# A change to a kernel

A Trainium2 kernel in raw Bass. Each change is traced through the code before it is run; then its result is given, and at the end why.

## The inputs

From the reference program:

~~~python
D_MODEL = 1024
BATCH = 1
SEQ = 512
DEPTH = 1
CTX_LEN = 256
GRID_W = 64
D_MIX = D_MODEL
D_ATTN = D_MIX // 2
D_CONV = D_MIX - D_ATTN
HEAD_DIM = 64
N_Q_HEADS = D_ATTN // HEAD_DIM
N_KV_HEADS = 2
GROUP = N_Q_HEADS // N_KV_HEADS
ROPE_AXIS_DIM = HEAD_DIM // 2
ROPE_THETA = 10000.0
Q_BLOCK = 128
CONV_WIDTH = 31
CONV_PAD = (CONV_WIDTH - 1) // 2
EPS = 1e-6
Q_LO, Q_HI = 0, D_ATTN
K_LO, K_HI = Q_HI, Q_HI + N_KV_HEADS * HEAD_DIM
V_LO, V_HI = K_HI, K_HI + N_KV_HEADS * HEAD_DIM
ZA_LO, ZA_HI = V_HI, V_HI + D_ATTN
GLU_LO, GLU_HI = ZA_HI, ZA_HI + 2 * D_CONV
ZC_LO, ZC_HI = GLU_HI, GLU_HI + D_CONV
D_IN = ZC_HI
N_MIXERS = 2
MIX_WIDTH = 3 * D_MODEL // 4
MEM_WIDTH = D_MODEL - MIX_WIDTH
MEM_HEADS = 4
MEM_HEAD_DIM = MEM_WIDTH // MEM_HEADS
MEM_TOKENS = 256
RWKV_HEADS = MIX_WIDTH // HEAD_DIM
DECAY_LORA = 64
ICLR_LORA = 64
GATE_LORA = 128
RWKV_COLS = 3 * MIX_WIDTH + DECAY_LORA + ICLR_LORA + GATE_LORA
RWKV_IN = RWKV_COLS + MEM_WIDTH
D_FF = 4 * D_MODEL
def setup_inputs(seed=0):
    out = dict(first_inputs(seed))
    for name, value in second_inputs(seed + 1).items():
        if name != "x":
            out[name + "_2"] = value
    return out
def setup_inputs(seed=0):
    import zlib
    import numpy as np
    out = dict(_drawn_inputs(seed))
    spreads = {}
    factors = {'ctx': 3.117,
     'b_mod': 2.964,
     'q_norm_w': 8.0,
     'k_norm_w': 8.0,
     'conv_b': 7.034,
     'conv_ln_w': 3.613,
     'conv_ln_b': 8.0,
     'b_pw': 5.864,
     'mem_norm_g_2': 8.0,
     'mem_q_norm_g_2': 8.0,
     'mem_k_norm_g_2': 8.0,
     'rw_w2_2': 4.837,
     'rw_a0_2': 3.578,
     'rw_k_k_2': 11.239,
     'rw_lnx_g_2': 11.696,
     'rw_lnx_b_2': 55.264,
     'norm_ffn_g_2': 3.637,
     'rw_r_k_2': 3.107}
    for name, (base, spread) in spreads.items():
        noise = np.random.default_rng([zlib.crc32(name.encode()), seed]).standard_normal(out[name].shape)
        drawn = base * np.exp(spread * noise) if base else spread * noise
        out[name] = jnp.asarray(drawn.astype(out[name].dtype))
    for name, factor in factors.items():
        out[name] = (out[name] * factor).astype(out[name].dtype)
    return out
~~~

## The kernel

This version passes the check below. Parts that the changes do not touch are left out, as marked.

~~~python
from contextlib import ExitStack
import numpy as np
import concourse.bass as bass
from concourse import mybir
F32 = mybir.dt.float32
F32R = mybir.dt.float32r
ALU = mybir.AluOpType
ACT = mybir.ActivationFunctionType
AX = mybir.AxisListType.X
P = 128
D = 1024
DK = D // P
# ... lines 13 to 15 left out
DH = 64
# ... lines 17 to 24 left out
C = 64
NC = S // C
G = 4
PARITIES = 2
HEADS = 2
LEVELS = (2, 4, 8, 16, 32)
# ... lines 31 to 135 left out
OWN_BUFFERS = 6
# ... lines 137 to 142 left out
def beside_chain(p, x):
    return f"{x}_{p + 2}" if p + 2 < NP else {"k": "qm0", "r": "qm1"}[x]
def norm_late(p):
    return 0 <= p < NP - 2
def beside_level(p, b):
    n = LEVELS.index(b)
    if p + 1 == NP:
        return {0: [f"gm_{p - 1}"], 1: [f"gv_{p - 1}"], 3: [f"gg_{p - 1}"]}.get(n, []), []
    ahead = {1: [f"v_{p + 1}"], 2: [f"gg_{p - 1}"] * (p > 0), 3: [f"gv_{p - 1}"] * (p > 0),
             4: [f"w_{p + 2}", f"A_{p + 2}"] * (p + 2 < NP)}.get(n, [])
    behind = {0: [f"gm_{p - 1}"] * (p > 0), 2: [f"mv_{p}"], 3: [f"bon_{p + 1}"], 4: [beside_chain(p, "k")]}.get(n, [])
    return ahead, behind
QZ_BLOCKS = [f"q{j}" for j in range(NQ)] + [f"zc{i}" for i in range(CK)] + [f"za{j}" for j in range(NQ)]
CTX_TILE = 5
def split_beside(n):
    if n < OWN_BUFFERS + 2:
        return {1: [OWN_BUFFERS], 2: [OWN_BUFFERS + 1], 5: [OWN_BUFFERS + 2], 6: [OWN_BUFFERS + 3]}.get(n, [])
    return [n + 2] * (n + 2 < len(IN_BLOCKS))
def psum_order():
# ... lines 162 to 205 left out
    for u in range(STEPS + VALUE_LAG):
# ... lines 207 to 210 left out
        for h in range(2):
            if 0 <= t < STEPS:
                for x in range(2):
                    o.append((f"pt{t}_{h}_{x}", 1, TURN_BANKS.get((t, h), (4, 5))[x]))
# ... lines 215 to 226 left out
    def aside(*names):
        for n in names:
            o.append((n, 1, side_banks[0][side[0] % len(side_banks[0])]))
            side[0] += 1
    side_banks = [(4, 5)]
    def memory_unit(i):
        if i < MUNITS:
            aside(*(f"e{i}_{h}" for h in range(HEADS)))
        if 0 <= i - MAHEAD < MUNITS:
            aside(f"et{i - MAHEAD}")
# ... lines 237 to 239 left out
    add(*(f"{x}_0" for x in "kwAr"), "vmem", "v_0", "kks_0", "bon_0", *(f"{x}_1" for x in "wAkr"), "kks_1")
    for p in range(NP):
# ... lines 242 to 247 left out
        for n, b in enumerate(LEVELS):
# ... lines 249 to 252 left out
            ahead, behind = beside_level(p, b)
            aside(*ahead)
            if final:
                if n in MU_AMID:
                    memory_unit(MU_AMID[n])
                if b == LEVELS[2]:
                    aside(f"mv_{p}")
            o.extend(update)
            aside(*behind)
            if final and n in MU_BEHIND:
                memory_unit(MU_BEHIND[n])
        o.extend((f"wu_{p}_{h}", 1, h) for h in range(HEADS))
        if final:
            memory_unit(MU_SOLVE)
# ... lines 267 to 272 left out
        for n in CHAIN:
            aside(*(beside_chain(p, x) for x, lo, hi in BESIDE_CHAIN[n - 1] if lo == 0 and not final))
# ... lines 275 to 281 left out
        if p + 2 < NP:
            aside(f"kks_{p + 2}")
        elif not final:
            aside("hs9")
# ... lines 286 to 295 left out
def tiles(name):
# ... lines 297 to 299 left out
    if kind in ("xf", "mv", "wu", "h", "yh") and name.count("_") >= 1 or kind.startswith("y") and kind[1:].isdigit():
# ... lines 301 to 305 left out
    last, fulls, frees, at, plan = [None] * 8, [0] * 8, [0] * 8, 0, {}
# ... lines 307 to 310 left out
        before = []
# ... lines 312 to 317 left out
        at = here + n
    return plan
def last_product(block):
# ... lines 321 to 324 left out
    return {"k": "kc", "v": "v_lo", "pw0": "pw1",
            "pw1": "pw3"}.get(block, block)
def build(nc, small, tables, xT, ctxT, memT, weights, saved, outT):
    plan = psum_plan()
    with ExitStack() as ctx:
# ... lines 330 to 340 left out
        def sem(name):
            return ctx.enter_context(nc.semaphore(name))
# ... lines 343 to 363 left out
        psum = ctx.enter_context(nc.psum_tensor("psum", [P, 8 * S], F32))
# ... lines 365 to 377 left out
        at = 16 * S
# ... lines 379 to 395 left out
        at = 0
# ... lines 397 to 407 left out
        half = at
        TM, TAM, WU = (region(half + i * 2 * S, G, HEADS, 2 * C) for i in range(3))
        at = half + 6 * S
        XX_AT = at
        XX = region(at, 2, S); at += 2 * S
        NT, Y, TK, TV, MAK, MRK = (region(at + i * S, NC, C) for i in range(6)); at += 6 * S
# ... lines 414 to 418 left out
        XT, XN = (heads_first(XX[:, i, :].rearrange("p (n t) -> p n t", t=C)) for i in range(2))
        NT, Y, MAK, MRK = map(heads_first, (NT, Y, MAK, MRK))
        TK, TV = map(pairs_first, (TK, TV))
# ... lines 422 to 439 left out
        CATL = over("mixed_low", "work", half, P, DK, S)
# ... lines 441 to 462 left out
        assert half + DK * S <= 2 * FH_TILES * S and 2 * FH_TILES * S + 4 * D <= WORKW
# ... lines 464 to 478 left out
        def rows(half):
            return slice(half * DH, (half + 1) * DH)
# ... lines 481 to 484 left out
        def by_parity(name):
            return bank(name).rearrange("p (q n) -> p q n", q=PARITIES)
# ... lines 487 to 510 left out
        q_ready, k_ready = sem("q_ready"), sem("k_ready")
        q_high, q_low, k_high, k_low = map(sem, ("queries_high_ready", "queries_low_ready", "keys_high_ready", "keys_low_ready"))
        zeroed = sem("zeroed")
        filler_ready = sem("filler_zeroed")
# ... lines 515 to 520 stand in the diff
        ctx_scaled, ctx_summed = sem("ctx_scaled"), sem("ctx_squares_summed")
        mem_sq, mem_summed, mem_normed = sem("memory_squares"), sem("memory_squares_summed"), sem("memory_normed")
        memory_weights_in, low_rank_in = sem("memory_weights_in"), sem("low_rank_weights_in")
        x_pair_in = [sem(f"x_pair_in{j}") for j in range(DK // 2)]
# ... lines 525 to 545 left out
        def bank(name, w=None, rows=slice(0, P)):
            b, n = plan[name][:2]
            return psum[rows, b * S:b * S + (w or n * S)]
        def bank_on(name):
            return psum[:, plan[name][0] * S:8 * S]
        def is_full(name):
            return full[plan[name][0]], plan[name][2]
        def is_free(name):
            return free[plan[name][0]], plan[name][3]
# ... lines 555 to 560 left out
        def split_used(q):
            name = SPLIT[q]
            if not name.startswith("down"):
                return is_full({"k": "kx", "v": "vx"}.get(name, name))
# ... lines 565 to 569 left out
        def full_inc(ins, name):
            ins.then_inc(full[plan[name][0]], 1)
        def free_inc(ins, name):
            ins.then_inc(free[plan[name][0]], 1)
# ... lines 574 to 580 left out
        for n, (name, frees, _) in enumerate(sigmoids):
# ... lines 582 to 647 left out
        def _(pe):
            order = iter(psum_order())
            def take(name, w=None, rows=slice(0, P)):
                assert next(order)[0] == name, name
                for before in plan[name][4]:
                    pe.wait_ge(*is_free(before))
                return bank(name, w, rows)
# ... lines 655 to 658 left out
            def sum_over(name, src, n, w, each=None):
                out = take(name, w)
                for k in range(n):
                    if each:
                        pe.wait_ge(each[0], each[1] + k)
                    last = pe.matmul(out, tab("ones"), src(k), start=k == 0, stop=k == n - 1)
                full_inc(last, name)
            def project(block_name, name, src, w=S, each=None):
                wt = loaded(block_name)
                out = take(name, w)
                for k in range(DK):
                    if each:
                        pe.wait_ge(each[0], each[1] + k)
                    last = pe.matmul(out, wt[:, k * P:(k + 1) * P], src(k), start=k == 0, stop=k == DK - 1)
# ... lines 673 to 685 left out
            def in_product(block_name, name, each=None):
                full_inc(split_product(block_name, take(name), lambda k: UH[:, k, :], lambda k: UL[:, k, :],
                                       each=each), name)
            def one(name, stationary, moving, w=S):
                full_inc(pe.matmul(take(name, w), stationary, moving, start=True, stop=True), name)
# ... lines 691 to 715 left out
            outs = {}
# ... lines 717 to 921 left out
            for m in range(DK):
# ... lines 923 to 925 left out
                full_inc(split_product(f"out{m}", take(f"out{m}"), lambda k: OUTH[:, k, :], lambda k: OUTL[k][:],
                                       order=OUT_ORDER, each=gated_tile if m == 0 else None), f"out{m}")
            def memory_keys(i, lo, hi):
                if lo == 0:
                    outs[i] = take(f"kmem{i}", SM)
                for k in range(lo, hi):
                    last = pe.matmul(outs[i], MEMW[:, i, k * P:(k + 1) * P], MEM[:, k, :], start=k == 0, stop=k == DK - 1)
                if hi == DK:
                    full_inc(last, f"kmem{i}")
            def memory_values(lo, hi):
                if lo == 0:
                    outs["vmem"] = take("vmem")
                for n in range(lo, hi):
                    t, k = divmod(n, DK)
                    last = pe.matmul(outs["vmem"][:, t * SM:(t + 1) * SM], MEM[:, k, t * P:(t + 1) * P],
# ... lines 941 to 955 left out
            for x in ("wdad", "gd"):
                full_inc(split_product(x, take(x), lambda k: UHX[:, k, :], lambda k: UL[:, k, :],
                                       each=pair_tile if x == "wdad" else None), x)
                head_sums(6 if x == "wdad" else 7, SM)
            def memory_unit(i):
# ... lines 961 to 972 left out
                if 0 <= v < MUNITS:
                    j, qt = v // MTILES, v % MTILES
                    if qt == 0:
                        outs["mo"] = take(f"mo{j}")
                    pe.wait_ge(*is_free(f"et{v}"))
                    for t in range(MT):
                        for h in range(HEADS):
                            last = pe.matmul(outs["mo"][rows(h), qt * P:(qt + 1) * P],
# ... lines 981 to 985 left out
            def project_part(name, lo, hi):
                x = name[0]
                if lo == 0:
                    outs[x] = take(name)
                last = split_product(name, outs[x], lambda k: UHX[:, k, :], lambda k: UL[:, k, :], order=range(lo, hi),
# ... lines 991 to 997 left out
            def rounded_sum(name, high, low):
                out = take(name)
# ... lines 1000 to 1008 left out
            def bonus_sum(p):
                if p < 1:
                    pe.wait_ge(bonus_in, p + 1)
                    one(f"bon_{p}", tab("heads"), T2)
                else:
                    pe.wait_ge(bonus_low, p)
                    rounded_sum(f"bon_{p}", BOH, BOL)
            def gn_mean(p):
                if norm_late(p):
                    pe.wait_ge(mean_low, p + 1)
                    rounded_sum(f"gm_{p}", NORMH, MEANL)
                    return
                pe.wait_ge(*is_free(f"yh_{p}"))
                one(f"gm_{p}", tab("heads"), CAT[:, p, :])
# ... lines 1023 to 1031 left out
            def turn_pairs(name, src):
                out = take(name).rearrange("p (c n) -> p c n", c=G)
                for c in range(G):
                    last = pe.transpose(out[:, c, :], src[:, 2 * c:2 * c + 2, :], tab("ident"))
                full_inc(last, name)
            QH = [(q, h) for q in range(PARITIES) for h in range(HEADS)]
            def flipped_products(p):
                a, b = AR[p % 2][:, 0], B[p % 2]
                take(f"nf_{p}")
# ... lines 1041 to 1048 left out
            def key_products(name, p, x):
                take(name)
# ... lines 1051 to 1057 left out
            def times_inverse_both(p, b):
                names = [f"y{b}_{p}_{h}" for h in range(HEADS)]
                outs = [take(name, G * C).rearrange("p (c t) -> p c t", c=G) for name in names]
                for c in range(G):
                    for q in range(PARITIES):
                        for h in range(HEADS):
                            ins = pe.matmul(outs[h][rows(q ^ h), c, :], NT[rows(1 - q), h, c, :],
# ... lines 1065 to 1067 left out
            def times_inverse(name, h):
                out = take(name, G * C).rearrange("p (c t) -> p c t", c=G)
                for c in range(G):
                    for q in range(PARITIES):
# ... lines 1072 to 1075 left out
            def inverse_update(name, h):
                take(name)
                out = bank(name).rearrange("p (k c t) -> p k c t", k=2, t=C)
                for c in range(G):
                    for q in range(PARITIES):
                        for k in range(2):
                            if k == 0:
                                ins = pe.matmul(out[rows(q), 0, c, :], Y[rows(q), h, c, :], XT[rows(q), h, c, :],
                                                start=True, stop=True)
                            else:
                                ins = pe.matmul(out[rows(1 - q), 1, c, :], XT[rows(q), h, c, :], Y[rows(q), h, c, :],
# ... lines 1087 to 1089 left out
            def last_update(name, h):
                out = take(name, G * C).rearrange("p (c t) -> p c t", c=G)
                for c in range(G):
                    for q in range(PARITIES):
                        ins = pe.matmul(out[rows(q), c, :], Y[rows(q), h, c, :], XT[rows(q), h, c, :],
                                        start=True, stop=True)
                        if c == G - 1:
                            full_inc(ins, name)
            def masked_values(p):
                pe.wait_ge(*is_free(f"ka_{p}"))
# ... lines 1100 to 1119 stand in the diff
                for c in range(G):
                    for q, h in QH:
                        ins = pe.matmul(out[rows(h), q, c, :], WU[rows(q), c, h, 0:C], TM[rows(q), c, h, :],
                                        start=True, stop=True)
                        if c == G - 1:
                            full_inc(ins, f"gr_{p}")
            def two_terms(name, first, second):
                take(name)
# ... lines 1128 to 1143 left out
            def next_state(p, n):
                out = take(f"h_{p}_{n}", C)
# ... lines 1146 to 1161 left out
            for p in range(NP):
# ... lines 1163 to 1169 left out
                for x, src in (("ta", AR[p % 2][:, 0]), ("tb", B[p % 2]), ("tk", KD[p % 2]), ("tv", v3)):
                    if x == "tv":
                        pe.wait_ge(*is_free(f"v_{p}"))
                    turn_pairs(f"{x}_{p}", src)
                prev = None
                for b in LEVELS:
# ... lines 1176 to 1184 left out
                    if p == NP - 1:
# ... lines 1186 to 1191 left out
                        memory_unit(MU_AMID.get(LEVELS.index(b)))
# ... lines 1193 to 1209 left out
                    if p == NP - 1:
                        memory_unit(MU_BEHIND.get(LEVELS.index(b)))
                    else:
# ... lines 1213 to 1219 left out
                            bonus_sum(p + 1)
                        if b == LEVELS[-1]:
                            project_part(beside_chain(p, "k"), 0, 2)
                    prev = b
                for h in range(HEADS):
# ... lines 1225 to 1231 stand in the diff
                else:
                    memory_unit(MU_SOLVE)
                for h in range(HEADS):
                    pe.wait_ge(*is_free(f"wu_{p}_{h}"))
# ... lines 1236 to 1240 left out
                two_terms(f"f_{p}", (lambda q, c, h: TM[rows(q), c, h, 0:C], lambda q, c, h: WU[rows(q), c, h, C:2 * C]),
                          (lambda q, c, h: TK[rows(q), c, h, :], lambda q, c, h: TV[rows(q), c, h, :]))
                pe.wait_ge(*is_free(f"ka_{p}"))
                two_terms(f"yu_{p}", (lambda q, c, h: WU[rows(q), c, h, C:2 * C], lambda q, c, h: TM[rows(q), c, h, C:2 * C]),
                          (lambda q, c, h: TV[rows(q), c, h, :], lambda q, c, h: MRK[rows(q), h, c, :]))
                for n in CHAIN:
# ... lines 1247 to 1249 left out
                    elif n > CHAIN[0]:
                        for x, lo, hi in BESIDE_CHAIN[n - 1]:
                            project_part(beside_chain(p, x), lo, hi)
# ... lines 1253 to 1258 left out
                    if n == CHAIN[1]:
                        pe.wait_ge(zeroed, 3)
                        pe.wait_ge(*is_free(f"gr_{p}"))
                        yh = take(f"yh_{p}")
# ... lines 1263 to 1276 left out
            def mixed_part(m, lo, hi):
                out = bank(f"mix{m}") if lo else take(f"mix{m}")
# ... lines 1279 to 1295 left out
            for h in range(HALVES):
                for m in range(h * FH_TILES, (h + 1) * FH_TILES):
                    full_inc(split_product(f"up{m}", take(f"up{m}"), lambda k: UH[:, k, :], lambda k: UL[:, k, :],
# ... lines 1299 to 1302 left out
                for m in range(DK):
                    out = take(f"down{h}_{m}")
# ... lines 1305 to 1314 left out
        def _(act):
# ... lines 1316 to 1320 left out
            def rms(name, out, w, scale, eps, done):
                act.wait_ge(*is_full(name))
                free_inc(act.activation(out, bank(name, w), ACT.Ln, bias=eps, scale=scale), name)
                act.wait_ge(*is_free(name))
                act.activation(out, out, ACT.Exp, scale=-0.5).then_inc(done, 1)
            def sigmoid(name, src, out=None, bias=0.0, scale=-1.0, rows=slice(0, P)):
                sigmoid_start(name, src, bias, scale, rows)
                sigmoid_end(name, out, rows)
            def sigmoid_start(name, src, bias=0.0, scale=-1.0, rows=slice(0, P)):
# ... lines 1330 to 1332 left out
                act.activation(SG[rows, n % 2, :], src, ACT.Exp, bias=bias, scale=scale).then_inc(exp_done[0], 1)
# ... lines 1334 to 1342 left out
            def head_squares(name, w=S, weight=None, rot_before=None):
# ... lines 1344 to 1346 left out
                if weight is not None:
                    if rot_before is not None:
                        act.wait_ge(*is_free(rot_before))
                    free_inc(act.activation(QW[:, 0:w], bank(name, w), ACT.Copy, scale=weight), name)
            def head_rstd(name, w=S):
                n = head_at[name]
# ... lines 1353 to 1358 stand in the diff
            act.preload_act_table_set("natural_log_exp_and_others")
            act.wait_ge(small_in, 16)
            act.activation(SILU_E, cols("cc", 0, 2 * DK), ACT.Exp, scale=-1.0).then_inc(c_exp, 1)
            act.wait_ge(c_den, 1)
# ... lines 1363 to 1367 left out
            def weights_high(q):
# ... lines 1369 to 1382 left out
                act.activation(wsplit(q)[0], room_of(b), ACT.Copy).then_inc(w_high, 1)
            def modulated_rows(k):
# ... lines 1385 to 1388 left out
                copy_out(f"m{k}", MODROW[:, k % 2 * P:(k % 2 + 1) * P], P)
# ... lines 1390 to 1409 left out
            def first_taps(i):
# ... lines 1411 to 1415 left out
                act.activation(CTS[i % 2], GLU[:, i, 1:1 + S], ACT.Copy, scale=w[1]).then_inc(conv_begun, 1)
            for n, x in enumerate(IN_BLOCKS):
# ... lines 1418 to 1438 left out
                if x == "v":
                    copy_out("vx", RS[:, 0, :])
                    flat = VT.rearrange("p a b -> p (a b)")
                if x == "q0":
                    copy_out("v_hi", flat[:, SC:SKEYS], S)
# ... lines 1444 to 1449 left out
                if x == "q1":
                    act.wait_ge(*is_free("kc"))
                    act.activation(KH[:], KTT, ACT.Copy).then_inc(k_high, 1)
                if SPLIT_AT["q0"] + 1 < n <= SPLIT_AT["q0"] + 1 + NQ:
                    j = n - SPLIT_AT["q0"] - 2
                    act.wait_ge(q_ready, j + 1)
                    act.activation(QHI[:, j, :], QD[:, j, :], ACT.Copy).then_inc(q_high, 1)
# ... lines 1457 to 1459 left out
            def exp_scores(i, out, name, w):
                free_inc(act.activation(out, bank(name, w), ACT.Exp,
                                        bias=NEGMAX[:, i % 4:i % 4 + 1],
                                        accum_out=ROWSUM[:, i % 4:i % 4 + 1]), name)
            def exp_pair(u, h):
                i = 2 * u + h
                act.wait_ge(negmax, i + 1)
                if i >= PROBS:
                    before = i - PROBS
                    act.wait_ge(*is_full(f"pt{before // 2}_{before % 2}_1"))
                exp_scores(i, PR[i % PROBS], f"s{u}_{h}", SKEYS)
            def turned_out(t, h):
                for x in range(2):
                    copy_out(f"pt{t}_{h}_{x}", PT[:, (2 * t + h) % TURNED, x * TURN_HALF * P:(x + 1) * TURN_HALF * P],
                             TURN_HALF * P)
            act.wait_ge(q_low, NQ)
            for u in range(STEPS + TURN_LAG):
# ... lines 1477 to 1484 left out
                if u == 2:
                    copy_out("v_lo", flat[:, 0:SC], SC)
                    copy_out("gate_m", MODROW)
# ... lines 1488 to 1499 left out
            for k in OUT_ORDER:
# ... lines 1501 to 1503 left out
                act.activation(OUTH[:, k, :], CAT[:, k, :], ACT.Copy).then_inc(out_high, 1)
# ... lines 1505 to 1518 left out
            for k in range(DK):
                act.wait_ge(normed, 1 + k)
                act.activation(UHX[:, k, :], U[:, k, :], ACT.Copy).then_inc(u_high, 1)
# ... lines 1522 to 1524 left out
            def shift_start(name, n, out):
                act.wait_ge(*is_full(name))
                act.activation(out, bank(name), ACT.Copy, scale=MU1[:, n:n + 1]).then_inc(partial, 1)
# ... lines 1528 to 1537 left out
            def memory_unit(i):
# ... lines 1539 to 1546 left out
                if 0 <= i - MAHEAD < MUNITS:
                    copy_out(f"et{i - MAHEAD}", MPT[(i - MAHEAD) % 2], HEADS * SM)
            def values_out(p):
                copy_out(f"yu_{p}", CAT[:, p, :].rearrange("p (c q t) -> p q c t", c=G, q=PARITIES),
                         src=by_parity(f"yu_{p}")[:, :, 0:G * C].rearrange("p q (c t) -> p q c t", c=G))
# ... lines 1552 to 1556 left out
            def pair_inputs(p):
# ... lines 1558 to 1574 left out
                else:
                    link(act.activation(HS[:, 0, :], K0, ACT.Square, scale=col("k_k", p)))
                    act.activation(KKH[:], HS[:, 0, :], ACT.Copy).then_inc(kk_high, 1)
# ... lines 1578 to 1583 left out
            def pair_values(p):
                if p:
                    act.wait_ge(*is_full(f"tv_{p - 1}"))
                    act.wait_ge(*is_free(f"bon_{p - 1}"))
                shift_start(f"v_{p}", MU_PAIR + 3 * p + 2, V0)
            def bonus_rounded(p):
                act.wait_ge(bonus_in, p + 1)
                act.wait_ge(*is_full(f"bon_{p - 1}"))
                act.activation(BOH[:], T2, ACT.Copy).then_inc(bonus_high, 1)
            def mean_rounded(p):
# ... lines 1594 to 1596 left out
                act.activation(NORMH[:], CAT[:, p, :], ACT.Copy).then_inc(mean_high, 1)
            def gate_out(p):
# ... lines 1599 to 1601 left out
                free_inc(act.activation(GG, bank(f"gg_{p}"), ACT.Copy), f"gg_{p}")
            def gn_squares(p):
                act.wait_ge(*is_free(f"gm_{p}"))
                if norm_late(p):
                    link(act.activation(HS[:, 1, :], CAT[:, p, :], ACT.Square))
                    act.activation(NORMH[:], HS[:, 1, :], ACT.Copy).then_inc(norm_high, 1)
# ... lines 1608 to 1611 left out
            def mixed_high(k):
                act.activation(CATH[:, k, :], CAT[:, k, :], ACT.Copy).then_inc(cat_high, 1)
# ... lines 1614 to 1619 left out
            copy_out("vmem", VMEM.rearrange("p a b -> p (a b)"))
            key_norm(1)
            act.activation(HEADS_R[:], tab("heads"), ACT.Copy).then_inc(heads_rounded, 1)
            for p in range(NP):
# ... lines 1624 to 1626 left out
                    act.wait_ge(*is_full(f"yu_{p - 1}"))
                for x, out in (("ta", TAM[:, :, :, 0:C]), ("tb", TM[:, :, :, 0:C]), ("tk", TK), ("tv", TV)):
                    copy_out(f"{x}_{p}", out, src=bank(f"{x}_{p}").rearrange("p (c h t) -> p c h t", c=G, h=HEADS))
                if p and p + 1 < NP:
# ... lines 1631 to 1638 stand in the diff
                        gn_rstd(p - 1)
                    if norm_late(p - 1) and b == LEVELS[2]:
                        gate_out(p - 1)
# ... lines 1642 to 1649 stand in the diff
                            for n in range(NP - 2):
                                if norm_late(n):
                                    act.wait_ge(gated, n + 1)
# ... lines 1653 to 1655 left out
                        memory_unit(MU_BEHIND.get(LEVELS.index(b)))
                    if p + 1 < NP and b == LEVELS[1]:
                        bonus_rounded(p + 1)
                        pair_values(p + 1)
                if p + 2 < NP:
                    pair_start(p + 2)
# ... lines 1662 to 1669 stand in the diff
                    if p == NP - 1:
                        memory_unit(MU_SOLVE)
                    values_out(p)
# ... lines 1673 to 1686 left out
            for q in range(SPLIT_AT["mix0"], len(SPLIT)):
                name = SPLIT[q - 1]
                if name.startswith("mix"):
# ... lines 1690 to 1692 left out
                    act.activation(UH[:, m, :], X[:, m, :], ACT.Copy, scale=col("g_ffn", m)).then_inc(u_high, 1)
                if name.startswith("up"):
# ... lines 1695 to 1701 left out
                    act.activation(FH[:, t, :], FS[:, t, :], ACT.Copy).then_inc(h_high, 1)
# ... lines 1703 to 1705 left out
        def _(vec):
# ... lines 1707 to 1749 left out
            def modulation_columns(g, i, bias):
# ... lines 1751 to 1754 left out
                free_inc(vec.tensor_tensor(out, turned, b, ALU.add), f"{g}_t")
# ... lines 1756 to 1763 left out
            def modulated_columns(k):
# ... lines 1765 to 1767 left out
                free_inc(vec.tensor_tensor(MOD[:, 0:2, k, :], turned, b.to_broadcast([P, 2, 2]), ALU.add), f"mt{k}")
# ... lines 1769 to 1787 left out
            for half in (4, 2, 1):
                ins = vec.tensor_tensor(CTXSQ[:, 0:half, :], CTXSQ[:, 0:half, :], CTXSQ[:, half:2 * half, :], ALU.add)
                if half > 1:
# ... lines 1791 to 1794 left out
            def glu(i):
                s = sigmoid_of(f"g{i}")
                vec.wait_ge(*is_full(f"a{i}"))
                free_inc(vec.tensor_tensor(GLU[:, i, PAD:PAD + S], bank(f"a{i}"), s, ALU.mult), f"a{i}")
# ... lines 1799 to 1810 left out
            def rotary(n):
                link(vec.tensor_tensor(T1, QW[:], tab("cos"), ALU.mult))
                vec.wait_ge(*is_full(f"rot{n}"))
                free_inc(vec.tensor_tensor(T2, bank(f"rot{n}"), tab("sin"), ALU.mult), f"rot{n}")
# ... lines 1815 to 1836 left out
            for n, x in enumerate(IN_BLOCKS):
                behind = split_beside(n) if n == OWN_BUFFERS else []
                for q in split_beside(n):
                    if q not in behind:
# ... lines 1841 to 1852 left out
                if x == "k":
# ... lines 1854 to 1859 left out
                    free_inc(scaled_product(KTT[:, 0:SC], bank("kc", SC), col("kn"), HR[:, 1, 0:SC]), "kc")
# ... lines 1861 to 1872 left out
                if x[0] == "z":
                    s = sigmoid_of(x)
                    out = ZC if x[1] == "c" else ZA
                    free_inc(vec.tensor_tensor(out[:, int(x[2]), :], bank(x), s, ALU.mult), x)
                if x in ("a2", "g2"):
                    half = "ag".index(x[0]) * DK // 2
                    context_scaled(half, half + DK // 2)
                taps = convolve_on(taps, more)
                for q in behind:
                    weights_low(q)
            def divide(i):
                at = 2 * i % 4
                for h in range(HEADS):
                    vec.wait_ge(*is_free(f"e{i}_{h}"))
                link(vec.reciprocal(ROWINV[:, at:at + 2], ROWSUM[:, at:at + 2]))
                for h in range(HEADS):
# ... lines 1889 to 1894 stand in the diff
                i = 2 * u % 4
                vec.reciprocal(INVERSE[:, 2 * u:2 * u + 2], ROWSUM[:, i:i + 2]).then_inc(inverse_ready, 1)
            def times_inverse_sums(j, x):
                vec.wait_ge(*is_full(f"spread{j}"))
                ins = vec.tensor_tensor(x, bank(f"spread{j}"), x, ALU.mult)
                free_inc(ins, f"spread{j}")
                return ins
            def gated_heads(j):
                vec.wait_ge(*is_full(f"o{j}"))
                free_inc(vec.tensor_tensor(CAT[:, j, :], bank(f"o{j}"), ZA[:, j, :], ALU.mult), f"o{j}")
            def turned_out(t, h):
                for x in (1, 0):
                    vec.wait_ge(*is_full(f"pt{t}_{h}_{x}"))
                    free_inc(vec.tensor_copy(PT[:, (2 * t + h) % TURNED, x * TURN_HALF * P:(x + 1) * TURN_HALF * P],
                                             bank(f"pt{t}_{h}_{x}", TURN_HALF * P)), f"pt{t}_{h}_{x}")
            def gated_conv(n):
                vec.wait_ge(*is_full(f"pw{n}"))
                free_inc(scaled_product(CAT[:, NQ + n, :], bank(f"pw{n}"), col("b_pw", n), ZC[:, n, :], ALU.add),
                         f"pw{n}")
            vec.wait_ge(*is_free("za3"))
            for u in range(STEPS + VALUE_LAG):
# ... lines 1916 to 1922 left out
                if u == 9:
# ... lines 1924 to 1926 left out
                    free_inc(ins, "cmean")
# ... lines 1928 to 1975 left out
            for m in range(DK):
# ... lines 1977 to 1979 left out
                free_inc(scaled_sum(X[:, m, :], bank(f"out{m}"), MOD[:, 2, m, 0:1], X[:, m, :]), f"out{m}")
# ... lines 1981 to 1993 left out
            def normalise(n, row, gain, behind=None):
                vec.wait_ge(rstd, n)
                for k in range(DK + 1):
                    if k < DK:
                        scaled_product(U[:, k, :], X[:, k, :], col(gain, k), RS[:, row, :]).then_inc(normed, 1)
                    if k and behind:
                        behind(k - 1)
# ... lines 2001 to 2006 left out
            free_inc(shift_end("wdad", 1, MU_WDAD, T1), "wdad")
# ... lines 2008 to 2013 left out
            free_inc(shift_end("gd", 2, MU_GD, T2), "gd")
            weights_low(SPLIT_AT["gd"] + 2)
            denominator("gd_sig")
            for i in range(2):
                vec.wait_ge(head_rs, 7 + i)
                free_inc(scaled_product(KMEM[:, i, :], bank(f"kmem{i}", SM), col("mkn"), HR[:, i, 0:SM]), f"kmem{i}")
            def memory_queries(i):
                vec.wait_ge(head_rs, 9 + i)
                free_inc(scaled_product(QM[:, i, :], bank(f"qm{i}"), MQN8, HR[:, i, :]), f"qm{i}")
            def memory_heads(j):
                vec.wait_ge(*is_full(f"mo{j}"))
                free_inc(vec.tensor_copy(CAT[:, NP + j, :], bank(f"mo{j}")), f"mo{j}")
# ... lines 2026 to 2035 left out
            def pair_input(p, x):
                i = "krv".index(x)
                free_inc(shift_end(f"{x}_{p}", 3 + 3 * p + i, MU_PAIR + 3 * p + i, (K0, R0, V0)[i]), f"{x}_{p}")
# ... lines 2039 to 2062 left out
            def least_norm(p):
                vec.wait_ge(*is_full(f"kks_{p}"))
                free_inc(vec.tensor_scalar(HR[:, 0, :], bank(f"kks_{p}"), KK_LEAST, None, ALU.max), f"kks_{p}")
            def bonus(p):
# ... lines 2067 to 2069 left out
                vec.wait_ge(*is_full(f"bon_{p}"))
                free_inc(vec.tensor_tensor(BV[p % len(BV)], bank(f"bon_{p}"), V0, ALU.mult), f"bon_{p}")
# ... lines 2072 to 2098 left out
            def gn_centre(p):
                vec.wait_ge(*is_full(f"gm_{p}"))
                free_inc(scaled_sum(CAT[:, p, :], bank(f"gm_{p}"), -1.0 / DH, CAT[:, p, :]), f"gm_{p}")
# ... lines 2102 to 2112 left out
            def gate(p):
# ... lines 2114 to 2120 left out
                free_inc(vec.tensor_tensor(o, bank(f"gg_{p}"), o, ALU.mult), f"gg_{p}")
# ... lines 2122 to 2146 left out
            for p in range(NP):
                vec.wait_ge(*is_full(f"nf_{p}"))
                vec.tensor_tensor(NT, flipped(f"nf_{p}")[:, :, 0], mask("before", HEADS, G), ALU.mult)
                free_inc(vec.tensor_tensor(XN, flipped(f"nf_{p}")[:, :, 1], mask("m1", HEADS, G), ALU.mult), f"nf_{p}")
                vec.wait_ge(*is_full(f"na_{p}"))
                link(vec.tensor_tensor(XT, by_head(f"na_{p}")[:, :, :, 0], mask("m1t", HEADS, G), ALU.mult))
                x3 = XX.rearrange("p k (n t) -> p (k n) t", t=C)
                vec.tensor_tensor(x3, x3, mask("eye", 2 * NC), ALU.add).then_inc(x_first, 1)
                free_inc(vec.tensor_tensor(TM[:, :, :, C:2 * C].rearrange("p c h t -> p h c t"),
# ... lines 2156 to 2160 left out
                for b in LEVELS:
                    if p + 1 < NP and b == LEVELS[2]:
                        pair_input(p + 1, "v")
                    for h in range(HEADS):
# ... lines 2165 to 2169 left out
                        else:
                            for half in range(2):
                                ins = vec.tensor_tensor(Y[rows(half), h], y[rows(1 - half)], m[rows(1 - half)], ALU.mult)
                        free_inc(ins, name)
                    if p == NP - 1 and b == LEVELS[0]:
                        gn_centre(p - 1)
                    if b == LEVELS[0 if p == NP - 1 else 1]:
                        vec.wait_ge(*is_full(f"ka_{p}"))
                        vec.tensor_tensor(MAK, by_head(f"ka_{p}")[:, :, :, 0], mask("before", HEADS, G), ALU.mult)
                        free_inc(vec.tensor_tensor(MRK, by_head(f"ka_{p}")[:, :, :, 1], mask("upto", HEADS, G),
                                                   ALU.mult), f"ka_{p}")
                    if p == NP - 1:
# ... lines 2182 to 2187 stand in the diff
                            bonus_rest(p + 1)
                        if b == LEVELS[3]:
                            decayed_a(p + 1)
                        if b == LEVELS[4]:
                            decayed_b(p + 1)
                    for h in range(HEADS):
# ... lines 2194 to 2204 left out
                        free_inc(vec.tensor_tensor(old, new, old, ALU.add), name)
# ... lines 2206 to 2218 left out
                    if p == NP - 1:
                        memory_unit(MU_BEHIND.get(LEVELS.index(b)))
                    if p + 1 < NP and b == LEVELS[3]:
                        scaled_b(p + 1)
# ... lines 2223 to 2228 stand in the diff
                        gn_finish(p - 1)
                        gate(p - 1)
                    if late:
# ... lines 2232 to 2238 left out
                vec.tensor_tensor(by_pair(GT), gr[:, :, :, 0:C], mask("eye", PARITIES, G), ALU.add).then_inc(gt_ready, 1)
                vec.wait_ge(*is_full(f"f_{p}"))
                elc = ELC[p % 2].rearrange("p (c q) -> p q c", q=PARITIES)[:, :, :, None].to_broadcast([P, PARITIES, G, C])
                free_inc(vec.tensor_tensor(by_pair(FB), by_parity(f"f_{p}")[:, :, 0:G * C].rearrange(
                    "p q (c t) -> p q c t", c=G), elc, ALU.mult), f"f_{p}")
                free_inc(vec.tensor_tensor(by_pair(RP), gr[:, :, :, C:2 * C], by_pair(AR[p % 2][:, 1]),
                                           ALU.add), f"gr_{p}")
                for n in CHAIN:
# ... lines 2247 to 2250 left out
                    free_inc(scaled_sum(H[:, n + 1, :], bank(name, C), ELC[p % 2][:, n:n + 1], FB[:, n, :]), name)
# ... lines 2252 to 2274 left out
                free_inc(vec.tensor_tensor(CAT[:, p, :], bank(f"yh_{p}"), CAT[:, p, :], ALU.add), f"yh_{p}")
# ... lines 2276 to 2290 left out
            for q in range(SPLIT_AT["mix0"], len(SPLIT) + 1):
                name = SPLIT[q - 1]
                if name.startswith("mix"):
                    m = int(name[3:])
                    vec.wait_ge(*is_full(name))
                    free_inc(vec.tensor_tensor(X[:, m, :], bank(name), X[:, m, :], ALU.add), name)
# ... lines 2297 to 2303 left out
                if name.startswith("up"):
# ... lines 2305 to 2309 left out
                    free_inc(scaled_product(FS[:, t, :], bank(name), 0.0, RS[:, 1, :], ALU.max), name)
# ... lines 2311 to 2313 left out
                if name.endswith(f"_{DOWN_BLOCKS - 1}"):
# ... lines 2315 to 2317 left out
                    free_inc(vec.tensor_tensor(X[:, m, :], bank(product), X[:, m, :], ALU.add), product)
                if SPLIT_AT[f"mix{PAIR_MIX + 1}"] <= q < len(SPLIT) - 1:
                    weights_low(q + 1)
def tables_of_shapes():
# ... lines 2322 to 2324 left out
    half = DH // 2
    freq = (10000.0 ** (-(np.arange(0, half, 2, dtype=np.float32)) / np.float32(half))).astype(np.float32)
    pos = np.where((dim < half)[:, None], (tok // GRID_W)[None, :], (tok % GRID_W)[None, :]).astype(np.float32)
    ang = pos * freq[dim % (half // 2)][:, None]
# ... lines 2329 to 2331 left out
    for d in range(P):
        if d % half < half // 2:
            rot[d + half // 2, d] = -1.0
            rot[d, d + half // 2] = 1.0
# ... lines 2336 to 2354 left out
def stationary(w, rows=None):
# ... lines 2356 to 2422 left out
        at = (A_AT if name[0] == "a" else G_AT) + int(name[1]) * P
# ... lines 2424 to 2427 left out
    two = np.concatenate
# ... lines 2429 to 2434 left out
    vec = {
        "norm_w": columns(a["norm_w"][0]), "b_shift": columns(b_mod[0:D]), "b_scale": columns(b_mod[D:2 * D]),
        "b_gate": columns(b_mod[2 * D:]), "qn": columns(two([a["q_norm_w"][0]] * 2)),
        "kn": columns(two([a["k_norm_w"][0]] * 2)), "conv_b": columns(a["conv_b"][0]),
        "ln_w": columns(a["conv_ln_w"][0]), "ln_b": columns(a["conv_ln_b"][0]), "b_pw": columns(a["b_pw"][0]),
        "conv_w": conv_w.T.reshape(CK, P, TAPS).transpose(1, 0, 2).reshape(P, -1),
# ... lines 2441 to 2462 left out
~~~

## The check

Each version is built for the chip and then run in the instruction-level simulator with its race detector on. The run must end, and the outputs must be finite and agree with the reference within bounds. A version can fail by a data race, a semaphore race, a deadlock, NaN or inf, wrong values, a read of memory that it has not written, or a refusal by the build. The simulator fills memory that was never written with NaN and refuses most reads of bytes that still belong to an earlier tile. The race detector takes semaphore waits and drains, with what follows from them, as order. Queue order serves between TensorE's matmuls and transposes, except in the row-tile case below; on another engine it does not order a compute instruction's write after an earlier compute instruction's read, whatever the distance. It also counts as data races, when nothing orders them, two engines on one PSUM bank and 32-partition quadrant, reads included; two matmuls from different row tiles of one tiling mode into one bank and quadrant; and two Pool instructions in which different Q7 cores both read or both write the same 16 partitions, the cores being counted from each operand's start partition. A wait on an engine's compute instruction covers its earlier compute instructions. Most reads of SBUF or PSUM bytes last written under another tensor's name are refused, padding included.

## Change 1, to the kernel above

~~~diff
--- before.py
+++ after.py
@@ -515,6 +515,7 @@
         negmax, probs_scaled = sem("negmax_ready"), sem("probs_scaled")
         inverse_ready, last_gate = sem("inverse_sums_ready"), sem("last_gate_scaled")
         squares_added = sem("conv_squares_added")
+        first_values = sem("first_head_values_out")
         conv_out, conv_sq, conv_rs, conv_ln, conv_act = map(
             sem, ("conv_out", "conv_squares", "conv_rstd", "conv_normed", "conv_act"))
         x_pairs, x_scaled, ctx_ready = sem("x_squares_paired"), sem("x_scaled"), sem("ctx_modulated")
@@ -1100,20 +1101,21 @@
                 pe.wait_ge(*is_free(f"tv_{p}"))
                 out = take(f"mv_{p}").rearrange("p (h c t) -> p h c t", h=HEADS, c=G)
                 for c in range(G):
-                    for h in range(HEADS):
-                        for q in range(PARITIES):
-                            ins = pe.matmul(out[rows(q), h, c, :], MAK[rows(q), h, c, :], TV[rows(q), c, h, :],
+                    for q in range(PARITIES):
+                        for h in range(HEADS):
+                            ins = pe.matmul(out[rows(q ^ h), h, c, :], MAK[rows(q), h, c, :], TV[rows(q), c, h, :],
                                             start=True, stop=True)
-                            if (c, h) == (G - 1, HEADS - 1):
-                                full_inc(ins, f"mv_{p}")
-            def solve(p, h):
-                out = take(f"wu_{p}_{h}").rearrange("p (c n) -> p c n", c=G)
+                        if c == G - 1:
+                            full_inc(ins, f"mv_{p}")
+            def solve(p):
+                outs = [take(f"wu_{p}_{h}").rearrange("p (c n) -> p c n", c=G) for h in range(HEADS)]
                 for c in range(G):
                     for q in range(PARITIES):
-                        ins = pe.matmul(out[rows(q), c, :], XT[rows(q), h, c, :], TAM[rows(q), c, h, :],
-                                        start=True, stop=True)
-                        if c == G - 1:
-                            full_inc(ins, f"wu_{p}_{h}")
+                        for h in range(HEADS):
+                            ins = pe.matmul(outs[h][rows(q ^ h), c, :], XT[rows(q), h, c, :], TAM[rows(q), c, h, :],
+                                            start=True, stop=True)
+                            if c == G - 1:
+                                full_inc(ins, f"wu_{p}_{h}")
             def transitions(p):
                 take(f"gr_{p}")
                 out = by_parity(f"gr_{p}").rearrange("p q (c n) -> p q c n", c=G)
@@ -1225,7 +1227,7 @@
                     pe.wait_ge(*is_free(f"ta_{p}"))
                     pe.wait_ge(*is_free(f"mv_{p}"))
                     pe.wait_ge(*is_free(f"xf_{p}_{h}"))
-                    solve(p, h)
+                solve(p)
                 if p + 1 < NP:
                     for x, lo, hi in BESIDE_CHAIN[0]:
                         project_part(beside_chain(p, x), lo, hi)
@@ -1353,6 +1355,10 @@
                 if n >= 2:
                     act.wait_ge(*heads[n - 2][1])
                 rms(f"hs{n}", HR[:, n % 2, 0:w], w, 1.0 / DH, EPS, head_rs)
+            def first_head_values(p):
+                act.wait_ge(*is_full(f"mv_{p}"))
+                act.activation(TAM[:, :, 0, C:2 * C], bank(f"mv_{p}").rearrange("p (h c t) -> p h c t", h=HEADS, c=G)[:, 0],
+                               ACT.Copy).then_inc(first_values, 1)
             def copy_out(name, out, w=None, src=None):
                 act.wait_ge(*is_full(name))
                 free_inc(act.activation(out, bank(name, w) if src is None else src, ACT.Copy), name)
@@ -1631,8 +1637,7 @@
                     key_norm(p + 1)
                 for b in LEVELS:
                     if b == LEVELS[3] and p + 1 < NP:
-                        copy_out(f"mv_{p}", TAM[:, :, :, C:2 * C],
-                                 src=bank(f"mv_{p}").rearrange("p (h c t) -> p c h t", c=G, h=HEADS))
+                        first_head_values(p)
                     if p and b == LEVELS[0]:
                         gn_squares(p - 1)
                     if p and b == LEVELS[3 if norm_late(p - 1) else 1]:
@@ -1642,8 +1647,7 @@
                     if p == NP - 1:
                         memory_unit(MU_AMID.get(LEVELS.index(b)))
                         if b == LEVELS[2]:
-                            copy_out(f"mv_{p}", TAM[:, :, :, C:2 * C],
-                                     src=bank(f"mv_{p}").rearrange("p (h c t) -> p c h t", c=G, h=HEADS))
+                            first_head_values(p)
                             for m in range(PAIR_MIX):
                                 weights_high(SPLIT_AT[f"mix{m}"])
                             act.wait_ge(*is_free(f"gr_{NP - 2}"))
@@ -1662,8 +1666,7 @@
                 if p == NP - 1:
                     act.wait_ge(*is_free(f"gg_{NP - 2}"))
                     mixed_high(NP - 2)
-                for h in range(HEADS):
-                    copy_out(f"wu_{p}_{h}", WU[:, :, h, :], src=bank(f"wu_{p}_{h}").rearrange("p (c n) -> p c n", c=G))
+                copy_out(f"wu_{p}_0", WU[:, :, 0, :], src=bank(f"wu_{p}_0").rearrange("p (c n) -> p c n", c=G))
                 if p + 2 < NP:
                     pair_inputs(p + 2)
                 else:
@@ -1889,6 +1892,12 @@
                     probs = MPR[i % (MAHEAD + 1)][:, h * SM:(h + 1) * SM]
                     ins = vec.tensor_scalar(probs, probs, ROWINV[:, at + h:at + h + 1], None, ALU.mult)
                 ins.then_inc(probs_scaled, 1)
+            def second_head_values(p):
+                vec.wait_ge(*is_full(f"mv_{p}"))
+                mv = bank(f"mv_{p}").rearrange("p (h c t) -> p h c t", h=HEADS, c=G)[:, 1]
+                vec.tensor_copy(TAM[rows(0), :, 1, C:2 * C], mv[rows(1)])
+                vec.wait_ge(first_values, p + 1)
+                free_inc(vec.tensor_copy(TAM[rows(1), :, 1, C:2 * C], mv[rows(0)]), f"mv_{p}")
             def invert_pair(u):
                 for h in range(2):
                     vec.wait_ge(*is_free(f"s{u}_{h}"))
@@ -2182,6 +2191,8 @@
                         memory_unit(MU_AMID.get(LEVELS.index(b)))
                     if late and b == LEVELS[1]:
                         changed_key(late)
+                    if b == LEVELS[3]:
+                        second_head_values(p)
                     if p + 1 < NP:
                         if b == LEVELS[2]:
                             unit_key(p + 1)
@@ -2223,6 +2234,11 @@
                         bonus(p + 1)
                 def by_pair(x):
                     return x.rearrange("p (c q) t -> p q c t", q=PARITIES)
+                vec.wait_ge(*is_full(f"wu_{p}_1"))
+                wu = bank(f"wu_{p}_1").rearrange("p (c n) -> p c n", c=G)
+                for half in range(2):
+                    ins = vec.tensor_copy(WU[rows(half), :, 1, :], wu[rows(1 - half)])
+                free_inc(ins, f"wu_{p}_1")
                 if p + 1 < NP:
                     weights_after(p + 1, "v")
                     if norm_late(p - 1):
~~~

### Trace

1. The hunks in order.
- New semaphore `first_values`.
- PE `masked_values`: loops become c, q, h; output moves to `out[rows(q ^ h), h, c, :]` in bank `mv_p`; `full_inc` fires at `c == G - 1`, once per q. `solve(p)` takes both `wu_p_0` and `wu_p_1`, writes `outs[h][rows(q ^ h), c, :]`, `full_inc` at `c == G - 1` per (q, h).
- PE call site: `solve(p)` moves behind the h loop of waits.
- ACT `first_head_values`: copies head 0 of `mv_p` to `TAM[:, :, 0, C:2C]`, increments `first_values`, does not free the bank.
- Two ACT call sites: `copy_out(mv_p)` replaced by `first_head_values(p)`.
- ACT copies only `wu_p_0` into `WU[:, :, 0, :]`.
- DVE `second_head_values`: two half copies of head 1 of `mv_p`, a wait on `first_values` between them, `free_inc` on the second.
- DVE calls it at `b == LEVELS[3]` for every p.
- DVE copies `wu_p_1` into `WU[:, :, 1, :]` in two swapped halves and frees it.

2. Counts on `full`. Old `masked_values`: the condition `(c, h) == (G-1, HEADS-1)` held for q = 0, 1, so 2 increments. New: after the h loop at c = 3, q = 0, 1, again 2. Old `solve`: c = 3, q = 0, 1, so 2 per `wu_p_h`. New: c = 3 gives (0,0), (0,1), (1,0), (1,1), again 2 per name. The plan's totals for full are unchanged. The increment at (c=3, q=0) sits on the h = 1 matmul; the Trainium skill, page "PSUM — Partial Sum Buffer", states that matmuls start and complete in program order, so it covers h = 0 of the same row tile.

3. Counts on `free`. `mv_p`: formerly one `free_inc` in `copy_out`, now one in `second_head_values`. The call `if b == LEVELS[3]` has the indentation of `if late and b == LEVELS[1]`, so it runs once for every p including the last. `wu_p_0`: one from ACT. `wu_p_1`: one from DVE. `first_values`: one increment per p (LEVELS[3] for p + 1 < NP, LEVELS[2] for the last), waited as p + 1: 1 at p = 0, NP at the last. The counts agree.

4. Row tiles in the new matmul order. Operands at `rows(q)`: q = 0 is partitions 0-63, q = 1 is 64-127, two row tiles. `masked_values`, c = 0: (q0,h0) writes partitions 0-63, columns 0-63; (q0,h1) partitions 64-127, columns 256-319; (q1,h0) partitions 64-127, columns 0-63; (q1,h1) partitions 0-63, columns 256-319. Do two row tiles now write one bank and quadrant? Yes: (q0,h1) and (q1,h0) are adjacent instructions, from row tiles 0 and 64, both into quadrants 2 and 3 of bank `mv_p`. In the old code each q wrote only `rows(q)`, so each quadrant saw one row tile. No `pe.wait_ge` stands inside the loop. The check counts two matmuls from different row tiles of one tiling mode into one bank and quadrant as a data race, and queue order does not serve across row tiles. All are 64 by 64 stationaries, one tiling mode. This holds on every schedule, at p = 0, c = 0.

5. The same question for `solve`. Bank `wu_p_0` (h = 0): q0 writes `rows(0)`, q1 writes `rows(1)`. Bank `wu_p_1` (h = 1): q0 writes `rows(1)`, q1 writes `rows(0)`. The order list places them in banks 0 and 1 (`(f"wu_{p}_{h}", 1, h)`). Inside each bank a quadrant sees one row tile only, so `solve` is clear. The contrast with step 4 is that `mv_p` keeps both heads in one bank.

6. Readers of `mv_p`. ACT waits `is_full(mv_p)` and reads `[:, 0]` on all 128 partitions, quadrants 0-3. DVE waits `is_full(mv_p)` and at once runs `vec.tensor_copy(TAM[rows(0), :, 1, C:2 * C], mv[rows(1)])`, a read of quadrants 2 and 3 of the same bank. `vec.wait_ge(first_values, p + 1)` comes only after that copy. Is the first DVE copy ordered against the ACT read some other way? For p = 0 both happen at LEVELS[3]. ACT's read is the first thing at that level. DVE reaches it after the Y products of that level, which wait on PE banks; PE there depends on earlier ACT work, but no printed wait reaches ACT's `first_head_values(0)`, whose only increment is `first_values`. DVE's copy carries no increment that ACT waits for before its read. The skill's PSUM page says reads against reads on one bank and quadrant collide, disjoint columns included. For the last p ACT reads a level earlier, and `memory_unit` waits may cover it; those lines are left out. For p = 0 the printed lines leave two engines unordered on quadrants 2 and 3: a second data race.

7. Second DVE copy. It reads quadrants 0-1 after `first_values >= p + 1`, so after the ACT read. Its `free_inc` covers the first DVE copy and, through the wait, ACT's read; PE's `is_free(mv_p)` before `solve` therefore sees all of `TAM[..., C:2C]` written.

8. Values. Head 1 of `mv_p` for parity q lies in `rows(1 - q)`; `TAM[rows(0), :, 1]` takes `mv[rows(1)]`, which is q = 0, and `TAM[rows(1)]` takes `mv[rows(0)]`, q = 1. Head 0 has q ^ 0 = q and is copied straight; shapes are [128, 4, 64] on both sides. `WU[rows(half), :, 1, :]` takes `wu[rows(1 - half)]`, the same swap. The data land where the old code put them. A DVE operation with PSUM input, fp32, 64 partitions and shifted output start has one PSUM input only, which is legal.

9. Overwrites by the new DVE writes. `TAM[:, :, 1, C:2C]` for p is written after `is_full(mv_p)`, which follows `solve(p - 1)` on PE; that `solve` is already waited on by DVE through `is_full(wu_{p-1}_1)`. `WU[:, :, 1, :]` was read by `gr`, `f` and `yu` of p - 1; DVE waits `is_full(f_{p-1})`, and the write follows `is_full(wu_p_1)`, later on PE in both row tiles. `wu_p_0` on ACT and `wu_p_1` on DVE are different banks. The removed ACT copy took only its `is_full(wu_p_1)` wait with it.

10. Deadlock. PE issues `mv_p` at level index 2 for p + 1 < NP; ACT reads at index 3; DVE at index 3 waits for `first_values`, which ACT raises before its other work of that level. The side bank of `mv_p` is retaken by PE at index 3 or later after DVE's free, which precedes DVE's update waits of that level. No cycle shows in the printed lines.

11. Weighing. Counts, values and progress hold. Two PSUM conflicts stand, both on `mv_0`. The first met is in `masked_values(0)`: matmuls of row tiles 0 and 64 into quadrants 2-3 of one bank, certain on every schedule. Behind it comes the DVE read of `mv[rows(1)]` ahead of the `first_values` wait, against ACT's read. The forecast is a data race reported on the bank of `mv_0`.

Verdict before the run: it fails with a data race (chance of passing: 3 in 100).

### Result

The version failed with a data race.

~~~text
PsumBankConflict: PSUM bank conflict (core 0): PE WRITE(psum) and the earlier PE WRITE(psum) both use PSUM bank 5, partitions 64-95, and nothing orders them: the earlier instruction is PE instruction #2034 and engine PE is only synchronized with PE instructions through #2000. PSUM collision: two Tensor Engine matmuls from different row tiles (stationary operands at SBUF partitions 0 and 64, tiling mode 64x64) write the same PSUM bank quadrant (partitions 64-127 and 64-127) without ordering. The PE array runs different row tiles of one tiling mode concurrently; on trn2 this is NRT error 1004 (PSUM_COLLISION) at 4 or more fp32 columns per matmul and silently wrong sums at 1-2 columns.
Prior Instruction I-3069 :  PE Matmult out=[dt.float32@psum_set+264960:[[4096, 64], [1, 64]]] in=[dt.float32@work_65_set+15424:[[22656, 64], [1, 64]], dt.float32@work_65_set+16128:[[22656, 64], [1, 64]]] start_tensor_calc=True stop_tensor_calc=True tile_size=(64, 64) tile_position=(0, 64) 
Current Instruction I-3070 :  PE Matmult out=[dt.float32@psum_set+264704:[[4096, 64], [1, 64]]] in=[dt.float32@work_65_set+1465344:[[22656, 64], [1, 64]], dt.float32@work_65_set+1465856:[[22656, 64], [1, 64]]] start_tensor_calc=True stop_tensor_calc=True tile_size=(64, 64) tile_position=(64, 64) 
~~~

## Trying a fix

Step 4 found it: I-3069 is (q0, h1), position (0, 64), column 256; I-3070 is (q1, h0), position (64, 64), column 0, both in bank 5. Each parity needs its own output quadrants. Step 6's unordered DVE read, and likely the last pair's late free, need mending too.

~~~diff
--- before.py
+++ after.py
@@ -1104,5 +1104,5 @@
                     for q in range(PARITIES):
                         for h in range(HEADS):
-                            ins = pe.matmul(out[rows(q ^ h), h, c, :], MAK[rows(q), h, c, :], TV[rows(q), c, h, :],
+                            ins = pe.matmul(out[rows(q), h, c, :], MAK[rows(q), h, c, :], TV[rows(q), c, h, :],
                                             start=True, stop=True)
                         if c == G - 1:
@@ -1896,7 +1896,6 @@
                 vec.wait_ge(*is_full(f"mv_{p}"))
                 mv = bank(f"mv_{p}").rearrange("p (h c t) -> p h c t", h=HEADS, c=G)[:, 1]
-                vec.tensor_copy(TAM[rows(0), :, 1, C:2 * C], mv[rows(1)])
                 vec.wait_ge(first_values, p + 1)
-                free_inc(vec.tensor_copy(TAM[rows(1), :, 1, C:2 * C], mv[rows(0)]), f"mv_{p}")
+                free_inc(vec.tensor_copy(TAM[:, :, 1, C:2 * C], mv), f"mv_{p}")
             def invert_pair(u):
                 for h in range(2):
@@ -2192,5 +2191,5 @@
                     if late and b == LEVELS[1]:
                         changed_key(late)
-                    if b == LEVELS[3]:
+                    if b == LEVELS[3 if p + 1 < NP else 2]:
                         second_head_values(p)
                     if p + 1 < NP:
~~~

With rows(q), each quadrant of mv_p sees one row tile, and the straight copy puts head 1 where solve reads it. DVE reads only after first_values, so ACT's read is over; counts stay two full and one free. For the last pair DVE frees at LEVELS[2], as ACT did, before later memory units can need the bank. The main risk is a left-out wait that depended on ACT's removed wu_p_1 copy, or a new cycle at LEVELS[2]; passing is likely. Chance of passing: 82 in 100.

The patched version passed the check.

The pass confirms that masked_values with one row tile per quadrant is clean and its values hold, in the simulator; the patched version was not run on a chip. The patch cures the fault. It gives up the q ^ h outputs in masked_values and the swapped halves of its copy. By the reasoning of step 5, a bank per head, as in solve, would keep both. The wait on first_values and the LEVELS[2] hunk were not tested alone; the latter guesses at left-out memory-unit lines.

## Why change 1 failed

The rule comes from the message and the Trainium skill, page "PSUM — Partial Sum Buffer": different row tiles of one tiling mode may not write one bank and quadrant unordered, disjoint columns included. Before the change, `masked_values` wrote `rows(q)`, which kept one row tile on each quadrant.

A chip would be harmed: with 64 fp32 columns per matmul, overlapping writes raise error 1004.

The trace in hindsight. The forecast was right, and step 4 decided it. Step 10 traced only p + 1 < NP; for p = NP - 1 the increment of `first_values` comes a level earlier, at `LEVELS[2]`, behind `memory_unit(MU_AMID...)`, while VectorE freed `mv_p` only at `LEVELS[3]`. Whether that late free could block progress rests on left-out lines. Step 6's race of ScalarE against VectorE was not run, since the check stopped earlier; its claim of no ordering wait rested partly on left-out lines. Step 2 took the plan's totals from the left-out `tiles`. The patched version keeps the new `solve` and `WU` copies, which supports steps 5 and 9, and step 8 for `WU`, in the simulator alone.

To carry over. When a change alters where tiled matmuls write, or which operand partitions they read, list for each PSUM bank and quadrant which row tiles write it. Writes from two row tiles of one tiling mode need different banks, different quadrants, or an ordering wait or an explicit drain between them, even at disjoint columns.
